# A change to a kernel

A Trainium2 kernel in Tile. Each change is traced through the code before it is run; then its result is given, and at the end why.

## The inputs

From the reference program:

~~~python
D_MODEL = 2048
BATCH = 1
SEQ = 256
DEPTH = 1
HEAD_DIM = 128
NSA_HEADS = 8
NSA_KV_HEADS = 2
SB_HEADS = 8
ROT_DIM = HEAD_DIM // 4
ROPE_THETA = 500000.0
CMP_LEN = 32
CMP_STRIDE = 16
SEL_LEN = 64
SEL_TOPN = 16
WINDOW = 512
FORCE_BONUS = 1000.0
QBLOCK = 128
SEL_QBLOCK = 32
MEM_LEN = 256
X_HEADS = 4
N_GROUPS = 4
EXPERTS_PER_GROUP = 8
N_EXPERTS = N_GROUPS * EXPERTS_PER_GROUP
D_EXPERT = 512
TOPK_IN_GROUP = 2
EPS = 1e-6
NSA_Q_W = NSA_HEADS * HEAD_DIM
NSA_KV_W = NSA_KV_HEADS * HEAD_DIM
SB_W = SB_HEADS * HEAD_DIM
X_W = X_HEADS * HEAD_DIM
IN_SIZES = (NSA_Q_W,) + (NSA_KV_W,) * 6 + (3 * NSA_HEADS, SB_W, SB_W, SB_W, D_MODEL, D_MODEL)
IN_WIDTH = sum(IN_SIZES)
kernel_name = "hybrid_nsa_stickbreak_hmoe_block"
~~~

## The kernel

This version passes the check below. Parts that the changes do not touch are left out, as marked.

~~~python
# ... lines 1 to 6 stand in the diff
import concourse.tile as tile
from concourse import mybir
from concourse._compat import with_exitstack
F32 = mybir.dt.float32
F32R = mybir.dt.float32r
BF = mybir.dt.bfloat16
I32 = mybir.dt.int32
AF = mybir.ActivationFunctionType
OP = mybir.AluOpType
AX = mybir.AxisListType
P = 128
D = 2048
T = 256
NEG = -1e30
EPS = 1e-6
SCALE = 128.0 ** -0.5
NE = 32
SL = 32
# ... lines 25 to 35 stand in the diff
        e = math.floor(math.log2(r)) - 5
        c = math.floor(r / 2.0 ** e) * 2.0 ** e
        parts.append(c)
        r -= c
    parts.append(r)
    return parts
_CST = {}
def _constants():
    p = np.arange(P)[:, None]
    c = np.arange(P)[None, :]
    parts = [
        ("ident", (p == c).astype(np.float32)),
        ("lneg", np.where(p >= c, -1.0, 0.0)),
        ("nones", np.full((P, P), -1.0)),
    ]
    parts.append(("vis", np.concatenate([(p >= 31).astype(np.float32), np.ones((P, 1))], 1)))
    parts.append(("iota", np.broadcast_to(np.arange(1, SL + 1), (P, SL))))
    inv = np.float32(500000.0) ** (-np.arange(16, dtype=np.float32) * np.float32(2.0 / 32))
    parts.append(("inv", np.broadcast_to(inv, (P, 16))))
    s = np.zeros((P, 32))
    s[np.arange(P), np.arange(P) % 32] = 1.0
    parts.append(("fold", s))
    parts.append(("desc", np.broadcast_to(64.0 - np.arange(8), (P, 8))))
    off = 0
    for n, a in parts:
        _CST[n] = (off, a.shape[1])
        off += a.shape[1]
    return np.ascontiguousarray(np.concatenate([a for _, a in parts], 1).astype(np.float32))
def _constants_bf():
    p = np.arange(P)[:, None]
    c = np.arange(P)[None, :]
    blk = np.arange(16)[None, :]
    parts = [p == c, np.where(c > p, NEG, 0.0), np.where(p >= c, NEG, 0.0), p < c, np.ones((P, P))]
    e, f = np.arange(8)[:, None], np.arange(8)[None, :]
    ahead = np.concatenate([f < e, f > e], 1).reshape(1, P)
    parts.append(np.broadcast_to(ahead, (P, P)))
    parts += [np.where((blk < 15) & (16 * blk + 31 <= p + i * P), 0.0, NEG) for i in range(2)]
    return np.ascontiguousarray(np.concatenate(parts, 1).astype(ml_dtypes.bfloat16))
_CST_ARRAY = _constants()
_CSTB_ARRAY = _constants_bf()
class Pump:
# ... lines 77 to 79 left out
    def add(self, gen, name=None):
        self.queue.append((gen, name))
    def now(self, gen, name=None):
        self.active.insert(0, (gen, name, True))
    def step(self):
        while self.queue and sum(not x[2] for x in self.active) < self.width:
            self.active.append((*self.queue.popleft(), False))
# ... lines 87 to 92 left out
    def until(self, *names):
        for _ in range(4000):
# ... lines 95 to 98 left out
    def wait(self, *names):
        while not all(n in self.done for n in names):
            yield
    def take(self, n=1):
        while self.banks < n:
            yield
        self.banks -= n
    def give(self, n=1):
        self.banks += n
@with_exitstack
def tile_block(ctx: ExitStack, tc: tile.TileContext, A, out, stop=None, dbg=None):
    nc = tc.nc
    mm = nc.tensor.matmul
    V, S = nc.vector, nc.scalar
    manual = ctx.enter_context(ExitStack())
    if MANUAL:
# ... lines 115 to 122 stand in the diff
    gap2 = ctx.enter_context(tc.tile_pool(name="gap2", bufs=1))
    gapr = ctx.enter_context(tc.tile_pool(name="gapr", bufs=1, side="right"))
    for pool, n in ((gap, 40), (gap2, 48), (gapr, 56)):
        pool.tile([P, n], F32, name="gap")
    att_stack, whl_stack = ExitStack(), ExitStack()
    att = att_stack.enter_context(tc.tile_pool(name="att", bufs=2))
    whl = whl_stack.enter_context(tc.tile_pool(name="whl", bufs=3, side="right"))
    pump = Pump(4)
    def a4(shape, dt, name):
        return big.tile(shape, dt, name=name, tag="a4")
    def wload(ap, pool=None):
        t = (pool or wpool).tile(list(ap.shape), F32, name="w", tag="w")
        nc.sync.dma_start(t, ap)
        return t
    def tap(name, ap):
        if dbg is not None and "d_" + name in dbg:
            nc.sync.dma_start(dbg["d_" + name], ap)
    def psum(tag, name="pt"):
        return ps.tile([P, 512], F32, name=name, tag=tag)
    def tok(i):
        return slice(i * P, (i + 1) * P)
    def split(hi, lo, src, scale=None):
        if scale is None:
            S.copy(hi, src)
            V.tensor_tensor(lo, src, hi.bitcast(F32), op=OP.subtract)
        else:
            S.activation(hi, src, AF.Copy, scale=scale)
            V.scalar_tensor_tensor(lo, src, scale, hi.bitcast(F32), op0=OP.mult, op1=OP.subtract)
    gains = cst.tile([P, 4, 16], F32, name="gains")
    ct = cst.tile([P, _CST_ARRAY.shape[1]], F32, name="ct")
    ctb = cst.tile([P, _CSTB_ARRAY.shape[1]], BF, name="ctb")
# ... lines 154 to 159 left out
    def load_small():
        nc.sync.dma_start(ct, A["cst"])
        nc.sync.dma_start(ctb, A["cstb"])
        nc.sync.dma_start(pos_i, A["pos"])
        nc.sync.dma_start(peT, A["peT"])
        nc.sync.dma_start(w2, A["w2"])
        nc.sync.dma_start(gw, A["w_g"])
        nc.sync.dma_start(wr, A["w_r"])
        nc.sync.dma_start(br, A["b_r"].to_broadcast([P, 36]))
    def C(n):
        o, w = _CST[n]
# ... lines 171 to 203 stand in the diff
    def k_steps(acc, q, L, last):
        for hh in range(2):
            wh, wl = next_half()
            hi, lo = L
            for jj in range(2):
                j = 2 * hh + jj
                for i in range(2):
                    mm(acc[i], hi[:, j, tok(i)], wh[:, jj], start=q + j == 0, stop=False)
                    mm(acc[i], hi[:, j, tok(i)], wl[:, jj], start=False, stop=False)
                    mm(acc[i], lo[:, j, tok(i)], wh[:, jj], start=False, stop=last and j == 3)
# ... lines 214 to 221 left out
    def slab(nq, L, finish, name, pre=None):
        if count[0] >= 2:
            pump.until(f"slab{count[0] - 2}")
        acc = [psum("acc", "acc") for _ in range(2)]
# ... lines 226 to 230 left out
    def rstd_of(ss, name, keep):
        v = sm.tile([P, 2], F32, name="rv")
        V.tensor_scalar(v, ss, 1.0 / D, EPS, op0=OP.mult, op1=OP.add)
        r = keep.tile([P, 2], F32, name=name)
        S.activation(r, v, AF.Sqrt)
        V.reciprocal(r, r)
        t = sm.tile([P, 2], F32, name="rt")
        V.tensor_tensor(t, r, r, op=OP.mult)
        V.tensor_tensor(t, t, v, op=OP.mult)
# ... lines 240 to 253 stand in the diff
        yield
        res[name] = rstd_of(s2, name, cst)
    R = {}
    identb, causb, strb, befb, oneb, aheadb = (ctb[:, x * P:x * P + P] for x in range(6))
    cmpb = ctb[:, 6 * P:].rearrange("p (i c) -> p i c", i=2)
# ... lines 259 to 271 stand in the diff
            V.scalar_tensor_tensor(ang, nrot, -float(c), ang, op0=OP.mult, op1=OP.add)
            yield
        V.tensor_scalar(ang, ang, 3.1415925, -3.1415925, op0=OP.min, op1=OP.max)
        S.activation(sinx[:, :, 16:32], ang, AF.Sin)
        V.tensor_scalar(sinx[:, :, 0:16], sinx[:, :, 16:32], -1.0, None, op0=OP.mult)
        S.activation(ang, ang, AF.Abs)
        V.tensor_scalar(ang, ang, -1.0, math.pi / 2, op0=OP.mult, op1=OP.add)
# ... lines 279 to 285 stand in the diff
        V.tensor_scalar(R["nrx"], R["rx"], -1.0, None, op0=OP.mult)
    def natural(acc, scale, n=512):
        nat = att.tile([P, 512], F32, name="nat")
        S.activation(nat[:, :n], acc, AF.Copy, scale=scale)
        return nat
    def rope(nat, i, nh):
        x = nat[:, :nh * P].rearrange("p (h d) -> p h d", h=nh)
# ... lines 293 to 300 left out
    def to_T(nat, n, dst, i):
        yield from pump.take()
        tp = psum("att", "tp")
        for x in range(n):
            nc.tensor.transpose(tp[:, tok(x)], nat[:, tok(x)], ident)
        yield
        V.tensor_copy(dst[:, :, tok(i)], tp[:, :n * P].rearrange("p (h t) -> p h t", h=n))
        pump.give()
    kvcT = a4([P, 4, T], F32, "kvcT")
    def fin_kvc(acc):
        yield from pump.wait("scales", "tables")
        for i in range(2):
            nat = natural(acc[i], R["rx"][:, i:i + 1])
            yield
            rope(nat, i, 2)
            yield
            yield from to_T(nat, 4, kvcT, i)
    kcT = cst.tile([P, 2, 16], F32, name="kcT")
    vc = cst.tile([16, 2, P], F32, name="vc")
    def compress():
        hid = []
        for b in range(2):
            xb = a4([P, 32, 32], F32, "xb")
# ... lines 324 to 366 left out
    def fin_kv(c):
        def fin(acc):
            yield from pump.wait("scales", "tables")
            for i in range(2):
                nat = natural(acc[i][:, :256], R["rx"][:, i:i + 1], 256)
# ... lines 372 to 379 left out
    def fin_T(dst, scale, roped):
        def fin(acc):
            for i in range(2):
                nat = natural(acc[i], R[scale][:, i:i + 1])
# ... lines 384 to 396 left out
    def head_gates():
        gs = a4([P, 16, 64], F32R, "gs")
# ... lines 399 to 407 left out
        gc = att.tile([64, T], F32, name="gc", bufs=1)
        S.copy(gc, gp[:64, :T])
        yield
        for i in range(2):
            mm(gp[:, 256 + 32 * i:288 + 32 * i], gc[:, tok(i)], C("fold")[:64], start=True, stop=True)
        yield
        for i in range(2):
            S.activation(gn[:, i], gp[:, 256 + 32 * i:280 + 32 * i], AF.Exp, scale=R["nrx"][:, i:i + 1])
        pump.give()
        V.tensor_scalar(gn, gn, 1.0, None, op0=OP.add)
        V.reciprocal(gn, gn)
    OA = [(a4([P, 4, T], F32R, "oh"), a4([P, 4, T], F32R, "ol")) for _ in range(2)]
    QN = [None, None]
    unit = {}
    def cmp_part(kv, i):
# ... lines 423 to 425 left out
        cp = psum("att", "cp")
        cv = cp[:, :64].rearrange("p (h c) -> p h c", h=4)
        for hh in range(4):
            mm(cv[:, hh], QN[kv][:, hh, tok(i)], kcT[:, kv], start=True, stop=False)
            mm(cv[:, hh], identb, cmpb[:, i], start=False, stop=True)
        yield
        m = sm.tile([P, 4], F32, name="cm")
        V.tensor_reduce(out=m, in_=cv, axis=AX.X, op=OP.max, negate=True)
        pc = sm.tile([P, 4, 16], F32, name="pc")
        V.tensor_tensor(pc, cv, m[:, :, None].to_broadcast([P, 4, 16]), op=OP.add)
        pump.give()
        S.activation(pc, pc, AF.Exp)
        yield
        den = sm.tile([P, 4], F32, name="cden")
        V.tensor_reduce(out=den, in_=pc, axis=AX.X, op=OP.add)
        V.reciprocal(den, den)
        gsel = gn[:, i].rearrange("p (h b) -> p h b", b=3)[:, h0:h0 + 4, 0]
        V.scalar_tensor_tensor(den, den, C("vis")[:, i:i + 1], gsel, op0=OP.mult, op1=OP.mult)
        V.tensor_tensor(pc, pc, den[:, :, None].to_broadcast([P, 4, 16]), op=OP.mult)
        yield
        yield from pump.take()
        pct = psum("att", "pct")
# ... lines 448 to 454 stand in the diff
    def sel_head(kv, i, hh):
        n, nb, h = (i + 1) * P, 2 * (i + 1), kv * 4 + hh
        qT = QN[kv]
        yield from pump.wait(f"q{kv}", "kv0", "kv1", "head_gates")
        if hh == 0:
            yield from pump.wait(("pv", kv - 1, i) if kv else "compress")
            unit[kv, i, "PT"] = att.tile([P, nb, 4, P], F32, name=f"PT{i}", tag=f"PT{i}", bufs=1)
        PT = unit[kv, i, "PT"]
        yield from pump.take()
        sp = psum("att", "sp")
        sv = sp[:, :2 * n].rearrange("p (b s) -> p b s", b=2)
        mm(sv, qT[:, hh, tok(i)], kswT[:, kv:4:2, :n], start=True, stop=False)
        mm(sv[:, :, i * P:], identb, causb[:, None, :].to_broadcast([P, 2, P]), start=False, stop=True)
        yield
        m = sm.tile([P, 2], F32, name="m")
        V.tensor_reduce(out=m, in_=sv, axis=AX.X, op=OP.max, negate=True)
        pn = att.tile([P, 2, T], F32, name="pn", bufs=3)
        den = sm.tile([P, 2], F32, name="den")
        for b in range(2):
            S.activation(pn[:, b, :n], sv[:, b], AF.Exp, bias=m[:, b:b + 1], accum_out=den[:, b:b + 1])
# ... lines 475 to 482 left out
        tp = psum("att", "tp")
        for x in range(nb):
            b, j = divmod(x, i + 1)
            nc.tensor.transpose(tp[:, tok(x)], pn[:, b, tok(j)], ident)
        yield
        S.copy(PT[:, :, hh], tp[:, :nb * P].rearrange("p (x t) -> p x t", x=nb))
        pump.give()
    def pv_part(kv, i):
        nb = 2 * (i + 1)
        yield from pump.wait(("cmp", kv, i), *((kv, i, hh) for hh in range(4)))
        yield from pump.take()
        PT = unit[kv, i, "PT"]
        o = psum("att", "o")
# ... lines 496 to 511 left out
    def sb_pair(g, pr):
# ... lines 513 to 517 left out
        if pr == 0:
            OB[g] = (a4([P, 4, T], F32R, "oh"), a4([P, 4, T], F32R, "ol"))
        Z, AT = [], []
        for x in range(2):
            hh = 2 * pr + x
            z = psum("att", "z")
            mm(z[:, 0:T], kT[:, hh, 0:P], qT[:, hh], start=True, stop=True, skip_group_check=True)
            mm(z[:, 0:P], identb, strb, start=False, stop=True, skip_group_check=True)
            mm(z[:, T:T + P], kT[:, hh, P:T], qT[:, hh, P:T], start=False, stop=True, skip_group_check=True)
            mm(z[:, T:T + P], identb, strb, start=False, stop=True, skip_group_check=True)
            Z.append(z)
        yield
        E = att.tile([P, 2, 384], F32, name="sbe", bufs=1)
        for x in range(2):
            S.activation(E[:, x], Z[x][:, :384], AF.Abs)
        yield
        S.activation(E, E, AF.Exp, scale=-1.0)
        yield
        S.activation(E, E, AF.Ln, bias=1.0)
# ... lines 537 to 544 left out
        for x in range(2):
            AT.append(att.tile([P, 384], F32, name="sba", tag="sba"))
            S.activation(AT[x], Z[x][:, :384], AF.Exp)
# ... lines 548 to 550 left out
        o = psum("att", "o")
        ov = o.rearrange("p (h t) -> p h t", h=2)
        for x in range(2):
            hh = 2 * pr + x
            mm(ov[:, x], v[:, 0, tok(hh)], AT[x][:, :T], start=True, stop=False, skip_group_check=True)
            mm(ov[:, x, P:], v[:, 1, tok(hh)], AT[x][:, T:], start=False, stop=True, skip_group_check=True)
        yield
        oh, ol = OB[g]
# ... lines 559 to 568 stand in the diff
            k = 4 * q + j
            split(L[q][0][:, j], L[q][1][:, j], t[:, j], gains[:, gi, k:k + 1])
            yield
    nc.sync.dma_start(gains, A["gains"])
    warm = sm.tile([P, 2], F32, name="rv")
    nc.gpsimd.memset(warm, 0.0)
    S.activation(warm, warm, AF.Square)
    zt = a4([P, 512], BF, "zt")
    nc.gpsimd.memset(zt, 0.0)
# ... lines 578 to 592 stand in the diff
        split(w0[n][0][:, jj], w0[n][1][:, jj], raw[0][:, j])
    halves[0], halves[1] = w0
    st["split"] = 2
    def x_rest():
        for q in range(1, 4):
            yield from xT_split(xt[q], q, 0, XL)
    first = [psum("acc", "acc") for _ in range(2)], [psum("att", "acc") for _ in range(2)]
    pump.banks -= 2
    pump.now(x_rest(), "x_rest")
    for q in every:
        while len(XL) <= q:
            pump.step()
        if q == 2:
# ... lines 606 to 612 stand in the diff
    evacuate(first[0], fin_kvc, "kvc")
    evacuate(first[1], fin_kv(0), "kv0")
    pump.add(compress(), "compress")
    pump.add(head_gates(), "head_gates")
    slab(4, XL, fin_kv(1), "kv1")
    for kv in range(2):
        QN[kv] = a4([P, 4, T], F32, "qT")
        slab(4, XL, fin_T(QN[kv], "rxs", True), f"q{kv}")
        add_nsa(kv)
    for g in range(2):
        KQV[g] = (a4([P, 4, T], F32, "kT"), a4([P, 4, T], F32, "qT"), a4([P, 2, 512], F32, "v"))
        slab(4, XL, fin_T(KQV[g][0], "rx", False), f"sk{g}")
        slab(4, XL, fin_T(KQV[g][1], "rxs", False), f"sq{g}")
        slab(4, XL, fin_nat(KQV[g][2], "rx"), f"sv{g}")
        for pr in range(2):
            pump.add(sb_pair(g, pr), ("sb", g, pr))
    def fin_gate(dst):
        def fin(acc):
            for i in range(2):
                S.activation(dst[:, i], acc[i], AF.Sigmoid, scale=R["rx"][:, i:i + 1])
# ... lines 633 to 635 left out
    for s in every:
        GA.append(a4([P, 2, 512], F32, "ga"))
# ... lines 638 to 645 left out
    for s in every:
# ... lines 647 to 649 left out
    def fin_yb(s, gb):
        def fin(acc):
            mh, ml = a4([P, 4, T], F32R, "mh"), a4([P, 4, T], F32R, "ml")
            ML.append((mh, ml))
            for i in range(2):
# ... lines 655 to 658 left out
                tp = psum("att", "tp")
# ... lines 660 to 666 left out
    for s in every:
        gb = a4([P, 2, 512], F32, "gb")
# ... lines 669 to 672 left out
    def squares(xr, ss, s, acc):
        for i in range(2):
            S.activation(acc[i], xr[:, i], AF.Square, accum_out=ss[:, i, s:s + 1])
    def turn(xr, pr):
        tp = psum("att", "tp").rearrange("p (a t) -> p a t", a=2)
        for a in range(2):
            for i in range(2):
                nc.tensor.transpose(tp[:, a, tok(i)], xr[:, i, tok(2 * pr + a)], ident)
        return tp
    def fin_o(s, xr):
        def fin(acc):
# ... lines 684 to 686 left out
            ch, cl = a4([P, 4, T], F32R, "ch"), a4([P, 4, T], F32R, "cl")
            for pr in range(2):
                yield from pump.take()
                tp = turn(xr, pr)
                yield
                for a in range(2):
                    j = 2 * pr + a
                    split(ch[:, j], cl[:, j], tp[:, a], gains[:, 1, 4 * s + j:4 * s + j + 1])
                pump.give()
            CL.append((ch, cl))
# ... lines 697 to 699 left out
    for s in every:
        xr = a4([P, 2, 512], F32, "x1")
        nc.gpsimd.dma_start(xr, A["x_slab"][s])
        X1.append(xr)
        slab(4, ML, fin_o(s, xr), f"o{s}", pre=pre_o if s == 0 else None)
# ... lines 705 to 719 stand in the diff
        yield
        r1 = rstd_of(s2, "r1", cst)
        R["r1s"] = cst.tile([P, 2], F32, name="r1s")
        V.tensor_scalar(R["r1s"], r1, SCALE, None, op0=OP.mult)
    def fin_cq(acc):
        yield from x_scale()
        yield from fin_T(qcT, "r1s", False)(acc)
    def fin_ck(acc):
        yield from pump.wait("mem")
        yield from fin_T(kmT, "rm", False)(acc)
    pump.add(mem_T(), "mem")
# ... lines 731 to 736 stand in the diff
        sp = psum("att", "sp").rearrange("p (i s) -> p i s", i=2)
        for i in range(2):
            mm(sp[:, i], qcT[:, hh, tok(i)], kmT[:, hh], start=True, stop=True)
        yield
        m = sm.tile([P, 2], F32, name="m")
        V.tensor_reduce(out=m, in_=sp, axis=AX.X, op=OP.max, negate=True)
        pn = att.tile([P, 2, T], F32, name="pn", bufs=3)
        den = sm.tile([P, 2], F32, name="den")
        for i in range(2):
            S.activation(pn[:, i], sp[:, i], AF.Exp, bias=m[:, i:i + 1], accum_out=den[:, i:i + 1])
# ... lines 747 to 753 left out
        tp = psum("att", "tp").rearrange("p (j t) -> p j t", j=2)
        for j in range(2):
            for i in range(2):
                nc.tensor.transpose(tp[:, j, tok(i)], pn[:, i, tok(j)], ident)
        yield
        if hh == 0:
            unit["x"] = att.tile([P, 4, 2, T], F32, name="PT1", tag="PT1", bufs=1)
        pT = unit["x"][:, hh]
        V.tensor_copy(pT, tp)
        pump.give()
        yield from pump.wait("cv")
        yield from pump.take()
        o = psum("att", "o")
        for j in range(2):
            mm(o[:, :T], vm[:, j, tok(hh)], pT[:, j], start=j == 0, stop=j == 1)
        yield
        split(OC[0][:, hh], OC[1][:, hh], o[:, :T])
        pump.give()
    pump.width = 3
    for hh in range(4):
        pump.add(cross(hh), ("x", hh))
    slab(4, MX, fin_nat(vm, "rm"), "cv")
    pump.until(*(("x", hh) for hh in range(4)))
    ss2 = cst.tile([P, 2, 4], F32, name="ss2")
    whole, parts = [slice(0, 512)], [slice(0, 256), slice(256, 512)]
    s2 = sm.tile([P, 2], F32, name="s2")
    V.tensor_scalar(s2, OC[0][:, 3, 0:2].bitcast(F32), 0.0, None, op0=OP.is_gt)
    S.activation(s2, s2, AF.Sqrt)
    pump.banks -= 1
    lp = psum("att", "lp")
    X2 = X1
    NT = []
    def logits(s):
        for j in range(4):
            k = 4 * s + j
            for i in range(2):
                mm(lp[:, i * 36:i * 36 + 36], NT[s][:, j, tok(i)], wr[:, k], start=k + i == 0, stop=k == 15,
                   skip_group_check=True)
    def fin_co(s):
        xr = X2[s]
        def fin(acc):
# ... lines 795 to 800 left out
            NT.append(a4([P, 4, T], F32, "nt"))
# ... lines 802 to 809 left out
                                gains[:, 3, 4 * s + 2 * pr:4 * s + 2 * pr + 2, None].to_broadcast([P, 2, T]), op=OP.mult)
            pump.give(2)
            if s < 3:
                squares(xr, ss2, s, acc)
            if s != 2:
# ... lines 815 to 828 stand in the diff
    s2 = sm.tile([P, 2], F32, name="s2")
    V.tensor_reduce(out=s2, in_=ss2, axis=AX.X, op=OP.add)
    r2 = rstd_of(s2, "r2", cst)
    def r_(shape, name):
        return rt.tile(shape, F32, name=name)
    def bc(ap, axis, shape):
        return ap.unsqueeze(axis).to_broadcast(shape)
# ... lines 836 to 838 left out
    wp = psum("acc", "wp")
    mm(wp[:36, :72], lg[:, 0], lg.rearrange("p i e -> p (i e)"), start=True, stop=True)
    for _ in range(WARM):
# ... lines 842 to 844 left out
        V.tensor_reduce(out=m, in_=src, axis=AX.X, op=OP.max)
        q = r_([P, 2, n], name + "q")
        V.tensor_tensor(q, src, bc(m, 2, [P, 2, n]), op=OP.is_equal)
        dsc = bc(C("desc")[:, :n], 1, [P, 2, n])
        V.tensor_tensor(q, q, dsc, op=OP.mult)
        f = r_([P, 2], name + "f")
        V.tensor_reduce(out=f, in_=q, axis=AX.X, op=OP.max)
        V.tensor_tensor(q, dsc, bc(f, 2, [P, 2, n]), op=OP.is_equal)
# ... lines 853 to 858 left out
    V.tensor_reduce(out=ein, in_=ein4.rearrange("p i g e -> p i e g"), axis=AX.X, op=OP.add)
    cmp = a4([P, 2, 8, 16], F32, "gs")
    for h, op in enumerate((OP.is_ge, OP.is_gt)):
# ... lines 862 to 864 left out
    V.tensor_reduce(out=place, in_=cmp, axis=AX.X, op=OP.add)
    sel = rt.tile([P, 2, 4, 8], BF, name="sel")
# ... lines 867 to 875 left out
    for _ in range(2):
        mm(wp, identb, ctb[:, :512], start=True, stop=True)
    slot = r_([P, 2, 32], "slot")
# ... lines 879 to 882 left out
    count_i = rt.tile([P, 32], I32, name="count_i")
    def combine():
        eg = r_([P, 2, 4], "eg")
        V.tensor_tensor(eg, lg[:, :, 0:4], bc(gm, 2, [P, 2, 4]), op=OP.subtract)
        S.activation(eg, eg, AF.Exp)
        pg = r_([P, 2], "pg")
        V.tensor_reduce(out=pg, in_=eg, axis=AX.X, op=OP.add)
        o1, o2, m1, w2e = r_([P, 2, 8], "o1"), r_([P, 2, 8], "o2"), r_([P, 2], "m1"), r_([P, 2], "w2e")
        V.tensor_scalar(o1, place, 0.0, None, op0=OP.is_equal)
        V.tensor_reduce(out=m1, in_=ein, axis=AX.X, op=OP.max)
        V.tensor_scalar(o2, place, 1.0, None, op0=OP.is_equal)
        V.tensor_tensor(ein, ein, o2, op=OP.mult)
        V.tensor_reduce(out=w2e, in_=ein, axis=AX.X, op=OP.add)
        V.tensor_tensor(w2e, w2e, m1, op=OP.subtract)
        S.activation(w2e, w2e, AF.Exp)
        w1e = r_([P, 2], "w1e")
        V.scalar_tensor_tensor(w1e, w2e, 1.0, pg, op0=OP.add, op1=OP.mult)
        V.reciprocal(w1e, w1e)
        V.tensor_tensor(w2e, w2e, w1e, op=OP.mult)
        V.tensor_tensor(o1, o1, bc(w1e, 2, [P, 2, 8]), op=OP.mult)
        V.tensor_tensor(o2, o2, bc(w2e, 2, [P, 2, 8]), op=OP.mult)
        V.tensor_tensor(o1, o1, o2, op=OP.add)
        V.tensor_tensor(comb4, bc(o1, 2, [P, 2, 4, 8]), og4, op=OP.mult)
        rk = psum("acc", "rk")
        for i in range(2):
            mm(rk[:, 64:96], oneb, sel[:, i], start=i == 0, stop=i == 1)
        V.tensor_copy(count_i, rk[:, 64:96])
        most = r_([P, 1], "most")
        V.tensor_reduce(out=most, in_=rk[:, 64:96], axis=AX.X, op=OP.max)
        V.tensor_copy(most_i, most)
    if stop == "front":
        combine()
        for s in every:
            nc.sync.dma_start(dbg["x2"][:, :, s], X2[s])
# ... lines 917 to 931 stand in the diff
        loaded[0] += 1
        if n in early:
            return early[n]
        if n in LATER:
# ... lines 936 to 945 stand in the diff
            XT[g] = ([], mo.tile([P, 2, 4, SL], F32, name="pg_", bufs=1))
            for i in range(2):
                for e in range(4):
                    V.tensor_scalar(XT[g][1][:, i, e], C("iota"), slot[:, i, 4 * g + e:4 * g + e + 1],
                                    r2[:, i:i + 1], op0=OP.is_equal, op1=OP.mult)
        L, pg_ = XT[g]
        if u % 2 == 0:
            L.append(a4([P, 8, P], F32, "xt"))
        gp = psum("att", "gx").rearrange("p (a t) -> p a t", a=4)
        for a in range(4):
            for i in range(2):
                mm(gp[:, a], X2[u][:, i, tok(a)], pg_[:, i].rearrange("p e s -> p (e s)"), start=i == 0, stop=i == 1)
        V.tensor_tensor(L[u // 2][:, 4 * (u % 2):4 * (u % 2) + 4], gp,
                        gains[:, 3, 4 * u:4 * u + 4, None].to_broadcast([P, 4, P]), op=OP.mult)
    def scatter(g, pT, ds, s, c):
        if len(YS) == s:
            YS.append(a4([P, 2, 512], F32, "y"))
        for i in range(2):
            yp = psum("att", "yp")[:, c]
            for x in range(2):
                mm(yp, pT[:, i], ds[:, x], start=x == 0, stop=x == 1)
            V.tensor_tensor(YS[s][:, i, c], (X2 if g == 0 else YS)[s][:, i, c], yp, op=OP.add)
# ... lines 968 to 971 left out
    def final_gains():
        rows = [a4([1, 1024], F32, "gs") for _ in range(2)]
        for h in range(2):
            nc.gpsimd.dma_start(rows[h], A["g_final"][:, h * 1024:(h + 1) * 1024])
        for h in range(2):
            GF.append(a4([P, 2, 512], F32, "gf"))
            for x in range(2):
                gp = psum("att", "gp")
                mm(gp, C("nones")[0:1], rows[h][:, x * 512:(x + 1) * 512], start=True, stop=True)
                S.activation(GF[h][:, x], gp, AF.Copy, scale=-1.0)
        YG.extend(a4([P, 2, 512], F32, "yg") for _ in every)
    def measure(s, c):
        col = 4 if c.start else s
        for i in range(2):
            junk = psum("att", "junk")
            S.activation(junk[:, c], YS[s][:, i, c], AF.Square, accum_out=ss3[:, i, col:col + 1])
        for i in range(2):
            nc.gpsimd.tensor_tensor(YG[s][:, i, c], YS[s][:, i, c], GF[s // 2][:, s % 2, c], op=OP.mult)
    def placing(g):
        pcm = mo.tile([P, 2, 4, SL], F32, name="pcm", bufs=1)
# ... lines 992 to 996 left out
        tq = psum("att", "tq")
        for i in range(2):
            nc.tensor.transpose(tq[:, tok(i)], pcm[:, i].rearrange("p e s -> p (e s)"), ident)
        pT = mo.tile([P, 2, P], F32R, name="pT")
        V.tensor_scalar(pT.rearrange("p a b -> p (a b)"), tq[:, :T], 0.0, None, op0=OP.is_gt)
        cw = mo.tile([P, 1], F32, name="cw")
        V.tensor_reduce(out=cw, in_=tq[:, :T], axis=AX.X, op=OP.add)
        return pT, cw
    pend = deque()
    for g in range(NG):
        last = g == NG - 1
        if g == NG - 2:
            final_gains()
        H = []
        for y in range(2):
            gu = psum("acc", "gu")
# ... lines 1013 to 1024 stand in the diff
            if y == 0:
                gs2 = a4([P, 2, 512], F32, "gs")
            gs = gs2[:, y]
            S.copy(gs, gu)
            if y == 0:
# ... lines 1030 to 1032 left out
            tp = psum("att", "tp").rearrange("p (f e a s) -> p f e a s", f=4, e=2, a=2)
            for f in range(4):
                nc.tensor.transpose(tp[:, f].rearrange("p e a s -> p (e a s)"), gs[:, tok(f)], ident)
            h = mo.tile([P, 4, 2, SL], F32, name="h", bufs=3)
            S.activation(h, tp[:, :, :, 0], AF.Silu)
            V.tensor_tensor(h, h, tp[:, :, :, 1], op=OP.mult)
            H.append(h)
        if last:
# ... lines 1041 to 1047 stand in the diff
                    mm(dd[SL * e:SL * e + SL], H[e // 2][:, f, e % 2], wd[e](f), start=f == 0, stop=f == 3)
            if not last and c.start == 0:
                gather_unit(g + 1, s)
            ds = a4([P, 2, 512], F32R, "ds")[:, :, c]
            split(ds[:, 0], ds[:, 1], dd, cw)
            pend.append((g, pT, ds, s, c))
            if s:
                scatter(*pend.popleft())
    scatter(*pend.popleft())
    manual.close()
    full = nc.values_load(most_i[0:1, 0:1], min_val=0, max_val=T)
    with tc.If(full > SL):
        over = mo.tile([P, 2, 32], F32, name="over")
# ... lines 1061 to 1067 stand in the diff
        for q in range(4):
            xt = a4([P, 4, T], F32, "xt")
            for j in range(4):
                gp = psum("att", "gx")
                for i in range(2):
# ... lines 1073 to 1109 stand in the diff
        S.activation(tmp, ss3[:, :, 4], AF.Sqrt)
    s2 = sm.tile([P, 2], F32, name="s2")
    V.tensor_reduce(out=s2, in_=ss3, axis=AX.X, op=OP.add)
    r3 = rstd_of(s2, "r3", rt)
    for s in every:
        V.tensor_scalar(YG[s][:, 0], YG[s][:, 0], r3[:, 0:1], None, op0=OP.mult)
        S.activation(YG[s][:, 1], YG[s][:, 1], AF.Copy, scale=r3[:, 1:2])
        nc.sync.dma_start(out[:, :, s * 512:(s + 1) * 512].rearrange("i p c -> p i c"), YG[s])
_IN_ORDER = [1024, 1536, 0, 512, 2048, 3608, 2584, 4632, 4120, 3096, 5144] + [5656 + 512 * s for s in range(8)]
def layout(inputs):
    f = {k: np.asarray(v) for k, v in inputs.items()}
    cc = np.ascontiguousarray
    def slabs(w, cols):
# ... lines 1123 to 1153 stand in the diff
    return A
def kernel(**inputs):
# ... lines 1156 to 1162 stand in the diff
    with tile.TileContext(nc) as tc:
        tile_block(tc, A, out)
    r = _run(nc, [{"in_" + n: a for n, a in arrays.items()}], core_ids=[0])
    return r.results[0]["out"].reshape(1, T, D)
~~~

## The check

Each version is built for the chip and then run in the instruction-level simulator with its race detector on. The run must end, and the outputs must be finite and agree with the reference within bounds. A version can fail by a data race, a semaphore race, a deadlock, NaN or inf, wrong values, a read of memory that it has not written, or a refusal by the build. The simulator fills memory that was never written with NaN and refuses most reads of bytes that still belong to an earlier tile. Tile gives a tile its slot at its first write; tiles of one tag take their slots in the order in which the code first writes them, while other ready work may be reordered; a deadlock over slots is found when the kernel is built.

## Change 1, to the kernel above

~~~diff
--- before.py
+++ after.py
@@ -1,6 +1,7 @@
 import math
 from collections import deque
 from contextlib import ExitStack
+from functools import partial
 import ml_dtypes
 import numpy as np
 import concourse.bass as bass
@@ -25,11 +26,9 @@
 NG = NE // 4
 TWO_PI_PARTS = 6
 MANUAL = False
-LENT = 4
-EXTRA = 0
 WARM = 9
 WARM0 = 9
-LATER = (17, 19, 21)
+LATER = (9,)
 def _pi_parts():
     r, parts = 2.0 * math.pi, []
     for _ in range(TWO_PI_PARTS - 1):
@@ -115,8 +114,8 @@
         manual.enter_context(tc.manual_schedule())
     cst = ctx.enter_context(tc.tile_pool(name="cst", bufs=1))
     gap = ctx.enter_context(tc.tile_pool(name="gap", bufs=1))
-    big = ctx.enter_context(tc.tile_pool(name="big", bufs=20))
-    wpool = ctx.enter_context(tc.tile_pool(name="wpool", bufs=6))
+    big = ctx.enter_context(tc.tile_pool(name="big", bufs=21))
+    wpool = ctx.enter_context(tc.tile_pool(name="wpool", bufs=4))
     ps = ctx.enter_context(tc.tile_pool(name="ps", bufs=4, space=bass.MemoryType.PSUM))
     sm = ctx.enter_context(tc.tile_pool(name="sm", bufs=4))
     rt = ctx.enter_context(tc.tile_pool(name="rt", bufs=1))
@@ -171,33 +170,26 @@
         return ct[:, o:o + w]
     ident = C("ident")
     every = range(4)
-    order = [A["w_in"][s, q] for q in every for s in range(2)]
-    order += [A["w_in"][s, q] for s in (4, 2, 3, 5, 6, 7, 8, 9, 10, 11, 12, 13, 14) for q in every]
-    order += [A["w_bra"][s, q] for s in every for q in range(2)]
-    for s in every:
-        order += [A["w_in"][15 + s, q] for q in every] + [A["w_brb"][s, q] for q in range(2)]
-    order += [A["w_o"][s, q] for s in every for q in every]
-    for n in ("w_cq", "w_ck", "w_cv"):
-        order += [A[n][q] for q in every]
-    order += [A["w_co"][s] for s in every]
+    nchunks = 2 * A["dense"].shape[0]
     st = {"used": 0, "split": 0}
     halves, raw = {}, {}
     def split_next():
         n = st["split"]
-        if n >= 2 * len(order):
+        if n >= 2 * nchunks:
             return
         st["split"] += 1
         c, hh = divmod(n, 2)
-        if c not in raw:
-            raw[c] = wload(order[c])
+        if c // 2 not in raw:
+            raw[c // 2] = wload(A["dense"][c // 2])
         wh = whl.tile([P, 2, 512], F32R, name="wh")
         wl = whl.tile([P, 2, 512], F32R, name="wl")
-        split(wh, wl, raw[c][:, 2 * hh:2 * hh + 2])
+        j = 4 * (c % 2) + 2 * hh
+        split(wh, wl, raw[c // 2][:, j:j + 2])
         halves[n] = (wh, wl)
     def next_half():
         n = st["used"]
         st["used"] += 1
-        while st["split"] <= n + 2 and st["split"] < 2 * len(order):
+        while st["split"] <= n + 2 and st["split"] < 2 * nchunks:
             split_next()
         return halves.pop(n)
     count = [0]
@@ -240,14 +232,14 @@
         V.tensor_scalar(t, t, -0.5, 1.5, op0=OP.mult, op1=OP.add)
         V.tensor_tensor(r, r, t, op=OP.mult)
         return r
-    def row_stats(tiles, name, res, key):
+    def row_stats(name, res, key):
         ss = sm.tile([P, 2, 2], F32, name="ss")
+        rows = wload(A[key])
+        yield
         for h in range(2):
-            tiles.append(wload(A[key][h]))
-            yield
-            for i in range(2):
-                junk = att.tile([P, 1024], BF, name="junk", bufs=1)
-                S.activation(junk, tiles[h][:, i], AF.Square, accum_out=ss[:, i, h:h + 1])
+            for i in range(2):
+                junk = att.tile([P, 1024], BF, name="junk", tag="nat")
+                S.activation(junk, rows[:, h, i], AF.Square, accum_out=ss[:, i, h:h + 1])
                 yield
         s2 = sm.tile([P, 2], F32, name="s2")
         V.tensor_reduce(out=s2, in_=ss, axis=AX.X, op=OP.add)
@@ -259,13 +251,13 @@
     cosx = cst.tile([P, 2, 32], F32, name="cosx")
     sinx = cst.tile([P, 2, 32], F32, name="sinx")
     def tables():
-        pos_f = sm.tile([P, 2], F32, name="pos_f")
+        pos_f = sm.tile([P, 2], F32, name="pos_f", bufs=1)
         V.tensor_copy(pos_f, pos_i)
-        ang = sm.tile([P, 2, 16], F32, name="ang")
+        ang = sm.tile([P, 2, 16], F32, name="ang", bufs=1)
         for i in range(2):
             V.tensor_scalar(ang[:, i], C("inv"), pos_f[:, i:i + 1], None, op0=OP.mult)
         yield
-        nrot = sm.tile([P, 2, 16], F32, name="nrot")
+        nrot = sm.tile([P, 2, 16], F32, name="nrot", bufs=1)
         V.tensor_scalar(nrot, ang, 1.0 / (2.0 * math.pi), None, op0=OP.mult)
         V.tensor_scalar(nrot, nrot, 12582912.0, 12582912.0, op0=OP.add, op1=OP.subtract)
         for c in _pi_parts():
@@ -279,7 +271,7 @@
         S.activation(cosx[:, :, 0:16], ang, AF.Sin)
         V.tensor_copy(cosx[:, :, 16:32], cosx[:, :, 0:16])
     def scales():
-        yield from row_stats(R["x_rows"], "rx", R, "x_nat")
+        yield from row_stats("rx", R, "x_nat")
         R["rxs"] = cst.tile([P, 2], F32, name="rxs")
         V.tensor_scalar(R["rxs"], R["rx"], SCALE, None, op0=OP.mult)
         R["nrx"] = cst.tile([P, 2], F32, name="nrx")
@@ -448,7 +440,7 @@
         for hh in range(4):
             nc.tensor.transpose(pct[:16, tok(hh)], pc[:, hh], ident)
         yield
-        pcT = att.tile([16, 512], F32, name="pcT")
+        pcT = att.tile([16, 512], F32, name="pcT", bufs=1)
         V.tensor_copy(pcT, pct[:16])
         pump.give()
         unit[kv, i, "pcT"] = pcT
@@ -559,10 +551,6 @@
         split(oh[:, 2 * pr:2 * pr + 2], ol[:, 2 * pr:2 * pr + 2], ov)
         pump.give()
     XL = []
-    def xT_tile(key, q):
-        t = wpool.tile([P, 4, T], F32, name="w", tag="w")
-        nc.sync.dma_start(t, A[key][q])
-        return t
     def xT_split(t, q, gi, L):
         L.append((a4([P, 4, T], F32R, "xhi"), a4([P, 4, T], F32R, "xlo")))
         for j in range(4):
@@ -578,15 +566,13 @@
     wp = psum("acc", "wp")
     for _ in range(WARM0):
         mm(wp, zt[:, :P], zt, start=True, stop=True)
-    xt = [wpool.tile([P, 4, T], F32, name="w", tag="w")]
-    raw[0] = wpool.tile([P, 4, 512], F32, name="w", tag="w")
-    for a, b, c in ((0, 0, 2), (1, 0, 1), (1, 1, 2), (0, 2, 4), (1, 2, 4)):
-        nc.sync.dma_start((raw[0] if a else xt[0])[:, b:c], (order[0] if a else A["xT"][0])[:, b:c])
-    for q in range(4):
-        if q:
-            xt.append(xT_tile("xT", q))
-            raw[2 * q] = wload(order[2 * q])
-        raw[2 * q + 1] = wload(order[2 * q + 1])
+    xt = [a4([P, 4, T], F32, "xt") for _ in every]
+    raw[0] = wpool.tile([P, 8, 512], F32, name="w", tag="w")
+    for a, b, c in ((0, 0, 2), (1, 0, 1), (1, 1, 2), (0, 2, 4), (1, 2, 4), (1, 4, 8)):
+        nc.sync.dma_start((raw[0] if a else xt[0])[:, b:c], (A["dense"] if a else A["xT"])[0][:, b:c])
+    for q in range(1, 4):
+        nc.sync.dma_start(xt[q], A["xT"][q])
+        raw[q] = wload(A["dense"][q])
     w0 = [(whl.tile([P, 2, 512], F32R, name="wh"), whl.tile([P, 2, 512], F32R, name="wl")) for _ in range(2)]
     for j, _ in enumerate(xT_split(xt[0], 0, 0, XL)):
         n, jj = divmod(j, 2)
@@ -606,7 +592,6 @@
             load_small()
             pump.now(tables(), "tables")
         if q == 1:
-            R["x_rows"] = []
             pump.now(scales(), "scales")
         for acc in first:
             k_steps(acc, q, XL[q], q == 3)
@@ -705,15 +690,11 @@
     MX, kmT, vm = [], a4([P, 4, T], F32, "kmT"), a4([P, 2, 512], F32, "vm")
     qcT = a4([P, 4, T], F32, "qcT")
     def mem_T():
-        nxt = xT_tile("memT", 0)
+        mt = wload(A["memT"])
         for q in range(4):
-            cur = nxt
-            if q < 3:
-                nxt = xT_tile("memT", q + 1)
-            yield from xT_split(cur, q, 2, MX)
+            yield from xT_split(mt[:, q], q, 2, MX)
             pump.done.add(f"mx{q}")
-        R["m_rows"] = []
-        yield from row_stats(R["m_rows"], "rm", R, "mem_nat")
+        yield from row_stats("rm", R, "mem_nat")
     def x_scale():
         s2 = sm.tile([P, 2], F32, name="s2")
         V.tensor_reduce(out=s2, in_=ss1, axis=AX.X, op=OP.add)
@@ -731,6 +712,14 @@
     slab(4, CL, fin_cq, "cq", pre=lambda q: pump.until(f"o{q}"))
     slab(4, MX, fin_ck, "ck", pre=lambda q: pump.until(f"mx{q}"))
     OC = (a4([P, 4, T], F32R, "oh"), a4([P, 4, T], F32R, "ol"))
+    early = {}
+    def lent(ap):
+        wt = [[a4([P, 2, 512], F32, "wa") for _ in range(2)] for _ in range(2)]
+        for a in range(2):
+            for h in range(2):
+                nc.sync.dma_start(wt[a][h], ap[:, a, 2 * h:2 * h + 2])
+        return lambda a, j: wt[a][j // 2][:, j % 2]
+    early[6] = lent(A["w_gu"][0, 3])
     def cross(hh):
         yield from pump.wait("cq", "ck")
         yield from pump.take()
@@ -815,14 +804,9 @@
                 yield
                 logits(s)
         return fin
-    early = {}
-    def lent(ap):
-        wt = [a4([P, 2, 512], F32, "wa") for _ in range(2)]
-        for h in range(2):
-            nc.sync.dma_start(wt[h], ap[:, 2 * h:2 * h + 2])
-        return lambda j: wt[j // 2][:, j % 2]
-    for n in range(16 - LENT, 16):
-        early[n] = lent(A[("w_eg", "w_eu")[n % 2]][n // 2 % 2, n // 4])
+    att_stack.close()
+    wleft = ctx.enter_context(tc.tile_pool(name="wleft", bufs=2))
+    early[7] = lent(A["w_gu"][1, 3])
     for s in every:
         slab(1, [OC], fin_co(s), f"co{s}")
     pump.until(*(f"co{s}" for s in every))
@@ -917,15 +901,12 @@
         nc.sync.dma_start(dbg["lg"], lg)
         nc.sync.dma_start(dbg["comb"], comb)
         nc.sync.dma_start(dbg["slot"], slot)
-        att_stack.close()
         whl_stack.close()
         return
-    att_stack.close()
     whl_stack.close()
-    wleft = ctx.enter_context(tc.tile_pool(name="wleft", bufs=4))
-    mo = ctx.enter_context(tc.tile_pool(name="mo", bufs=2))
-    wright = ctx.enter_context(tc.tile_pool(name="wright", bufs=3, side="right"))
-    slots = [wpool] * 6 + [wleft] * 4 + [wright] * 3 + [None] * EXTRA
+    wright = ctx.enter_context(tc.tile_pool(name="wright", bufs=1, side="right"))
+    mo = ctx.enter_context(tc.tile_pool(name="mo", bufs=2, side="right"))
+    slots = [wpool] * 2 + [wleft] * 2 + [wpool] * 2 + [wright]
     loaded, taken = [0], [0]
     def wnext(ap):
         n = loaded[0]
@@ -936,10 +917,8 @@
             return lent(ap)
         p = slots[taken[0] % len(slots)]
         taken[0] += 1
-        if p is None:
-            return lent(ap)
         t = wload(ap, p)
-        return lambda j: t[:, j]
+        return lambda a, j: t[:, a, j]
     XT, YS = {}, []
     def gather_unit(g, u):
         if u == 0:
@@ -1013,12 +992,12 @@
             for q in every:
                 if g == 0 and y == 0:
                     gather_unit(0, q)
-                w = [wnext(A[key][4 * g + 2 * y + x, q]) for x in range(2) for key in ("w_eg", "w_eu")]
+                w = [wnext(A["w_gu"][4 * g + 2 * y + x, q]) for x in range(2)]
                 for j in range(4):
                     k = 4 * q + j
                     for b in range(4):
                         e = 2 * y + b // 2
-                        mm(gu[SL * b:SL * b + SL], XT[g][0][k // 8][:, k % 8, SL * e:SL * e + SL], w[b](j),
+                        mm(gu[SL * b:SL * b + SL], XT[g][0][k // 8][:, k % 8, SL * e:SL * e + SL], w[b // 2](b % 2, j),
                            start=k == 0, stop=k == 15)
                 if pend:
                     scatter(*pend.popleft())
@@ -1041,7 +1020,12 @@
             V.tensor_scalar(ss3[:, 0, 0:1], H[1][:, 0, 0, 0:1], 0.0, None, op0=OP.is_gt)
             S.activation(ss3[:, 1, 0:1], ss3[:, 0, 0:1], AF.Sqrt)
         for s, c in ((s, c) for s in every for c in (parts if last and s == 3 else whole)):
-            wd = [wnext(A["w_ed"][4 * g + e, s][:, :, c]) for e in range(4)]
+            if last and s == 3:
+                wl4 = wnext(A["w_dl"][c.start // 256])
+                wd = [partial(wl4, e) for e in range(4)]
+            else:
+                w2e = [wnext(A["w_dn"][2 * g + y, s]) for y in range(2)]
+                wd = [partial(w2e[e // 2], e % 2) for e in range(4)]
             dd = psum("acc", "dd")[:, c]
             for f in range(4):
                 for e in range(4):
@@ -1061,7 +1045,7 @@
         V.tensor_scalar(over, slot, float(SL), None, op0=OP.is_gt)
         V.tensor_tensor(over, over, comb, op=OP.mult)
         dg = mo.tile([P, 2, P], F32, name="pT")
-        tmp = mo.tile([P, 2], F32, name="co")
+        tmp = mo.tile([P, 2], F32, name="tmp", bufs=1)
         for i in range(2):
             V.tensor_scalar(dg[:, i], ident, r2[:, i:i + 1], None, op0=OP.mult)
         XA = []
@@ -1073,37 +1057,43 @@
                     mm(gp[:, tok(i)], X2[q][:, i, tok(j)], dg[:, i], start=True, stop=True)
                 S.activation(xt[:, j], gp[:, :T], AF.Copy, scale=gains[:, 3, 4 * q + j:4 * q + j + 1])
             XA.append(xt)
-        with tc.For_i(0, NE, 1) as e:
-            here = nc.values_load(count_i[0:1, bass.ds(e, 1)], min_val=0, max_val=T)
-            with tc.If(here > SL):
-                co = mo.tile([P, 2], F32, name="co")
-                for i in range(2):
-                    V.tensor_copy(co[:, i:i + 1], over[:, i, bass.ds(e, 1)])
-                gu = [psum("acc", "gu") for _ in range(4)]
-                for q in range(4):
-                    for b, key in enumerate(("w_eg", "w_eu")):
+        pairs = count_i.rearrange("p (z x) -> p z x", x=2)
+        over2 = over.rearrange("p i (z x) -> p i z x", x=2)
+        gu2 = A["w_gu"].rearrange("(z x) q p k j c -> z x q p (k j) c", x=2)
+        dn2 = A["w_dn"].rearrange("z s p x f c -> z x s p f c")
+        for x in range(2):
+            with tc.For_i(0, NE // 2, 1) as z:
+                here = nc.values_load(pairs[0:1, bass.ds(z, 1), x], min_val=0, max_val=T)
+                with tc.If(here > SL):
+                    co = mo.tile([P, 2], F32, name="co")
+                    for i in range(2):
+                        V.tensor_copy(co[:, i:i + 1], over2[:, i, bass.ds(z, 1), x])
+                    gu = [psum("acc", "gu") for _ in range(4)]
+                    for q in range(4):
+                        w = wpool.tile([P, 8, 512], F32, name="w", tag="w")
+                        nc.sync.dma_start(w, gu2[bass.ds(z, 1), x, q].rearrange("o p j c -> (o p) j c"))
+                        for b in range(2):
+                            for j in range(4):
+                                for i in range(2):
+                                    mm(gu[2 * b + i], XA[q][:, j, tok(i)], w[:, 4 * b + j],
+                                       start=q + j == 0, stop=q + j == 6)
+                    GS, HT = a4([P, 2, 512], F32, "gs"), a4([P, 2, 512], F32, "ds")
+                    for i in range(2):
+                        gs = GS[:, i]
+                        S.activation(gs, gu[i], AF.Silu)
+                        V.scalar_tensor_tensor(gs, gu[2 + i], co[:, i:i + 1], gs, op0=OP.mult, op1=OP.mult)
+                        tp = psum("att", "tp")
+                        for f in range(4):
+                            nc.tensor.transpose(tp[:, tok(f)], gs[:, tok(f)], ident)
+                        V.tensor_copy(HT[:, i], tp)
+                    for s in every:
                         w = wpool.tile([P, 4, 512], F32, name="w", tag="w")
-                        nc.sync.dma_start(w, A[key][bass.ds(e, 1), q].rearrange("o p j c -> (o p) j c"))
-                        for j in range(4):
-                            for i in range(2):
-                                mm(gu[2 * b + i], XA[q][:, j, tok(i)], w[:, j], start=q + j == 0, stop=q + j == 6)
-                GS, HT = a4([P, 2, 512], F32, "gs"), a4([P, 2, 512], F32, "ds")
-                for i in range(2):
-                    gs = GS[:, i]
-                    S.activation(gs, gu[i], AF.Silu)
-                    V.scalar_tensor_tensor(gs, gu[2 + i], co[:, i:i + 1], gs, op0=OP.mult, op1=OP.mult)
-                    tp = psum("att", "tp")
-                    for f in range(4):
-                        nc.tensor.transpose(tp[:, tok(f)], gs[:, tok(f)], ident)
-                    V.tensor_copy(HT[:, i], tp)
-                for s in every:
-                    w = wpool.tile([P, 4, 512], F32, name="w", tag="w")
-                    nc.sync.dma_start(w, A["w_ed"][bass.ds(e, 1), s].rearrange("o p f c -> (o p) f c"))
-                    for i in range(2):
-                        yp = psum("att", "yp")
-                        for f in range(4):
-                            mm(yp, HT[:, i, tok(f)], w[:, f], start=f == 0, stop=f == 3)
-                        V.tensor_tensor(YS[s][:, i], YS[s][:, i], yp, op=OP.add)
+                        nc.sync.dma_start(w, dn2[bass.ds(z, 1), x, s].rearrange("o p f c -> (o p) f c"))
+                        for i in range(2):
+                            yp = psum("att", "yp")
+                            for f in range(4):
+                                mm(yp, HT[:, i, tok(f)], w[:, f], start=f == 0, stop=f == 3)
+                            V.tensor_tensor(YS[s][:, i], YS[s][:, i], yp, op=OP.add)
         for s in every:
             for c in parts if s == 3 else whole:
                 measure(s, c)
@@ -1123,31 +1113,40 @@
         k = w.shape[0] // 512
         return np.stack([cc(w[:, c:c + 512].reshape(k, 4, P, 512).transpose(0, 2, 1, 3)) for c in cols])
     def halves(x):
-        return cc(x.reshape(2, P, 2, 1024).transpose(2, 1, 0, 3))
+        return cc(x.reshape(2, P, 2, 1024).transpose(1, 2, 0, 3))
     def tr(x):
         return cc(x.T.reshape(4, 4, P, T).transpose(0, 2, 1, 3))
     x, mem, w_in = f["x"][0], f["mem"][0], f["w_in"][0]
     every = range(0, D, 512)
+    w_in, w_bra, w_brb, w_o = (slabs(w, c) for w, c in (
+        (w_in, _IN_ORDER), (f["w_br_nsa"][0], every), (f["w_br_sb"][0], every), (f["w_o"][0], every)))
+    cq, ck, cv = (slabs(f[n][0], [0])[0] for n in ("w_cq", "w_ck", "w_cv"))
+    co = slabs(f["w_co"][0], every)
+    order = [w_in[s, q] for q in range(4) for s in range(2)]
+    order += [w_in[s, q] for s in (4, 2, 3, 5, 6, 7, 8, 9, 10, 11, 12, 13, 14) for q in range(4)]
+    order += [w_bra[s, q] for s in range(4) for q in range(2)]
+    for s in range(4):
+        order += [w_in[15 + s, q] for q in range(4)] + [w_brb[s, q] for q in range(2)]
+    order += [w[s, q] for w in (w_o,) for s in range(4) for q in range(4)]
+    order += [w[q] for w in (cq, ck, cv) for q in range(4)] + [co[s, 0] for s in range(4)]
+    dense = np.stack([np.concatenate(order[n:n + 2], 1) for n in range(0, len(order), 2)])
+    eg, eu, ed = f["w_eg"][0].reshape(NE, D, 512), f["w_eu"][0].reshape(NE, D, 512), f["w_ed"][0].reshape(NE, 512, D)
     A = {
-        "xT": tr(x), "memT": tr(mem), "x_nat": halves(x), "mem_nat": halves(mem),
+        "xT": tr(x), "memT": cc(tr(mem).transpose(1, 0, 2, 3)), "x_nat": halves(x), "mem_nat": halves(mem),
         "x_slab": cc(x.reshape(2, P, 4, 512).transpose(2, 1, 0, 3)),
         "pos": cc(f["positions"].reshape(2, P).T.astype(np.int32)),
         "gains": cc(np.stack([f[n][0].reshape(16, P).T for n in ("g_mix", "g_cross", "g_mem", "g_moe")], 1)),
-        "w_in": slabs(w_in, _IN_ORDER),
-        "w_g": cc(w_in[:, 2560:2584].reshape(16, P, 24).transpose(1, 0, 2)),
+        "dense": dense,
+        "w_g": cc(f["w_in"][0][:, 2560:2584].reshape(16, P, 24).transpose(1, 0, 2)),
         "peT": cc(np.stack([f["cmp_pe_k"][0].T, f["cmp_pe_v"][0].T], 1)),
         "w1": cc(np.stack([f[n][0].reshape(2, 16, P, P).transpose(0, 2, 1, 3)
                            for n in ("cmp_w1_k", "cmp_w1_v")])),
         "w2": cc(np.stack([f["cmp_w2_k"][0], f["cmp_w2_v"][0]], 1)),
-        "w_bra": slabs(f["w_br_nsa"][0], every), "w_brb": slabs(f["w_br_sb"][0], every),
-        "w_o": slabs(f["w_o"][0], every),
-        "w_cq": slabs(f["w_cq"][0], [0])[0], "w_ck": slabs(f["w_ck"][0], [0])[0], "w_cv": slabs(f["w_cv"][0], [0])[0],
-        "w_co": slabs(f["w_co"][0], every)[:, 0],
         "w_r": cc(np.concatenate([f["w_rg"][0], f["w_re"][0]], 1).reshape(16, P, 36).transpose(1, 0, 2)),
         "b_r": cc(np.concatenate([f["b_rg"][0], f["b_re"][0]])[None]),
-        "w_eg": cc(f["w_eg"][0].reshape(NE, 4, 4, P, 512).transpose(0, 1, 3, 2, 4)),
-        "w_eu": cc(f["w_eu"][0].reshape(NE, 4, 4, P, 512).transpose(0, 1, 3, 2, 4)),
-        "w_ed": cc(f["w_ed"][0].reshape(NE, 4, P, 4, 512).transpose(0, 3, 2, 1, 4)),
+        "w_gu": cc(np.stack([eg, eu], 1).reshape(NE, 2, 4, 4, P, 512).transpose(0, 2, 4, 1, 3, 5)),
+        "w_dn": cc(ed.reshape(NE // 2, 2, 4, P, 4, 512).transpose(0, 4, 3, 1, 2, 5)),
+        "w_dl": cc(ed[NE - 4:, :, 1536:].reshape(4, 4, P, 2, 256).transpose(3, 2, 0, 1, 4)),
         "g_final": cc(f["g_final"][None]),
         "cst": _CST_ARRAY, "cstb": _CSTB_ARRAY,
     }
@@ -1156,7 +1155,7 @@
     import concourse.bacc as _bacc
     from concourse.bass_utils import run_bass_kernel_spmd as _run
     arrays = layout(inputs)
-    nc = _bacc.Bacc("TRN2", target_bir_lowering=False, num_devices=1)
+    nc = _bacc.Bacc("TRN2", target_bir_lowering=False, num_devices=1, dynamic_dma_scratch_size=2048)
     A = {n: nc.dram_tensor("in_" + n, a.shape, mybir.dt.from_np(a.dtype), kind="ExternalInput").ap()
          for n, a in arrays.items()}
     out = nc.dram_tensor("out", (2, P, D), F32, kind="ExternalOutput").ap()
~~~

### Trace

1. Hunks in order.
- Imports `partial`; `LENT` and `EXTRA` go; `LATER = (9,)`.
- `big` 20→21 bufs, `wpool` 6→4; tag "w" tiles grow from 8 KiB to 16 KiB per partition.
- `split_next` reads pairs of chunks from `A["dense"]`.
- `row_stats` makes one load [P,2,2,1024]; `junk` joins tag "nat".
- `pos_f`, `ang`, `nrot`, `pcT` get bufs=1.
- `xt` moves to tag "a4"; `raw[0..3]` are [P,8,512].
- `mem_T` makes one load.
- `lent` takes four a4 tiles; `early[6]` precedes `cross`, `early[7]` precedes the `co` slabs.
- `att_stack.close()` and `wleft` (2 bufs) move ahead of the `co` slabs; `wright` 1 buf; `mo` goes right.
- Expert loads use `w_gu`, `w_dn`, `w_dl`; `tmp` gets its own tag; the overflow loop splits by `x`.
- New layouts; `dynamic_dma_scratch_size=2048`.

2. Dense indexing. Chunk count: 8+52+8+24+16+12+4 = 124, so 62 pairs and `nchunks` = 124. The new `order` repeats the old sequence. Half n=0: c=0, j=0. n=3: c=1, hh=1, j=6, `raw[0][:, 6:8]`. n=247: c=123, raw[61], j=6. Concatenation on axis 1 puts chunk 2m in 0:4 and 2m+1 in 4:8. The start-up DMAs cover `raw[0]` 0:1, 1:2, 2:4, 4:8 and `xt[0]` 0:2, 2:4, so every column read is written.

3. Slots of "w" at start. `raw[0..3]` fill all four. At q==1 `scales` loads `rows`, a fifth, which needs `raw[0]` released. `w0` consumed halves 0 and 1. `next_half` at n=0 splits half 2, at n=1 half 3, both inside q=0. So `raw[0]`'s last reader is written before the `rows` load and depends on nothing later. `raw[4]` comes at half 16, triggered at n=14 in q=3, after `raw[1]` was finished at n=5. `load_small` is written after `rows` on sync, at most a delay and not a cycle.

4. Slots of "w" in the cross phase. `mt` is held over 16 splits while `cq` walks raw pairs. Live together: `mt` or `rows`, plus at most two raw tiles, since lookahead is three halves. That is within 4. `xT_split(mt[:, q])` reads `t[:, j]`, shape [P,T]; `memT` is transposed to [P,q,j,T], which matches.

5. `halves` now gives axes (p, h, i, c), and `rows[:, h, i]` matches. `junk` is 2 KiB of bf16, the size of `nat`, write-only, and its reader-free slot releases after its own activation. A `nat` tile allocated meanwhile has two slots to rotate through.

6. bufs=1 tiles. `tables` runs once, one tile per tag. `pcT` is different: `cmp_part` runs four times and the reader is `pv_part`, which waits on `sel_head` results. The second `V.tensor_copy(pcT, ...)` needs the first `pv_part`'s matmuls, and holds a PSUM bank meanwhile. Whether `cmp_part(kv,1)` is written before `pv_part(kv,0)` depends on the wait at lines 423 to 425 and on `add_nsa`, which are left out. Tile may reorder other ready work, and `sel_head` needs other "att" banks. The risk is in the "att" PSUM tag: `pct` held, with `o` written later and no other bank free. The printed lines neither show nor exclude this.

7. Slots of "a4" (21). At `early[6]`, live: X1 4, MX 8, `kmT`, `vm`, `qcT` 3, OC 2, giving 17; CL was last read by `cq`. Four `wa` tiles make 21, exactly full, as was intended by raising the count. `vm` and OC are first written later, when only those 21 compete. At `early[7]`: MX, `kmT`, `vm`, `qcT` are dead, so X 4, OC 2, wa 8, NT 4 = 18. In the expert phase: X2 4, wa 8, XT 2, then `lent` at n=9 adds 4 after `early[6]` or alongside it, 18, plus `gs` and `cmp`. Later YS 4, GF 2, YG 4, XT 4, `gs`, `ds` fit once the lent tiles die. At start, `xt` 4, XL 8, `zt`, `kvcT` are far below 21.

8. `early` indices. With g=0, y=0, n = 2q+x, so q=3 gives n=6 for expert 0 and n=7 for expert 1: `A["w_gu"][0,3]` and `[1,3]` agree. `w_gu` has axes (e,q,p,k,j,c). `w[b // 2](b % 2, j)` picks expert x=b//2 and gate or up by b%2, the old order of `w[b]`. `lent` returns `wt[a][j//2][:, j%2]`, loaded from `ap[:, a, 2h:2h+2]`, consistent. n=9 is a `w_gu` load of the same shape.

9. Down weights. `w_dn` has axes (z,s,p,x,f,c); `2*g+y` is pair z, so e=2y+x gives expert 4g+e. `w_dl` is (half,p,e,f,256) over columns 1536 onward; `c.start // 256` is 0 or 1 and `t[:, e, f]` is [P,256], as `dd[:, c]`. For `wl4`, n is near the end, neither early nor in `LATER`. The local name `w2e` lives in `tile_block`, separate from `combine`'s own.

10. Slot ring: wpool 4, wleft 2, wright 1, matching the pools. At most two tiles are needed together, so each successor waits only on earlier matmuls.

11. SBUF. Early: big 84 KiB + wpool 64 = 148, against 80 + 48 = 128, so +20 KiB. Savings: `junk` 2 KiB, `pcT` 2 KiB, `sm` about 0.9 KiB, net +15.1 KiB. The Trainium skill (SBUF — State Buffer) puts the descriptor scratch at 16 KiB of 224; at 2048 bytes it returns 14 KiB. Net need is about 1.1 KiB more than before. `att` was about 33 KiB: nat 4, gc 1, PT 4+8, pn 6, sbe 3, sba 3, pcT 2, plus unseen tiles, so `wleft` at 32 KiB sits in its place. `whl` is 24 KiB, refilled by `wright` 16 and `mo` near 5. The `cst`, `rt` and hidden sizes are left out, so the total cannot be formed; 148 + 33 + 24 = 205 leaves 17 KiB of 222 for them.

12. Earlier close of `att`. `fin_co` and the routing lines printed use `psum("att")` as a tag of `ps`, and `a4`, `sm`, `rt`, not the pool. `pump.until(("x", hh))` precedes the close. Reuse by `wleft` waits on releases.

13. Smaller scratch. The Trainium skill (DMA: Bandwidth & Descriptors) places the GpSimd descriptor rings there. Users are `x_slab` loads, 128 runs each, and the `g_final` rows. 16-byte descriptors over 16 partitions of 2 KiB give 2048 for the 16 partitions together, enough for one such load.

14. Overflow branch. `pairs[0:1, ds(z,1), x]` and `over2` select expert 2z+x; `gu2` merges (k j), so `w[:, 4*b+j]` is right; `dn2` yields [P,4,512] with 8 KiB runs. `tmp` previously shared "co" and now has its own tag.

15. Weighing. No index or layout fault was found. Possible faults, in order: SBUF space within about a KiB of the old margin (refusal), then a slot cycle from `pcT` at one buffer or the exactly full "a4" count (deadlock). None is certain from the printed lines. The riskiest new access is the `early[6]` load, closed by `bufs=21` against 21 live tiles. The forecast is a pass.

Verdict before the run: it passes the check (chance of passing: 62 in 100).

### Result

The version passed the check.

## Why change 1 passed

A near version deadlocked:

~~~text
DeadlockException: Deadlock detected!
Tile gs_9276 (needed by I-9170, BassTileLoopBlock from kernel.py::1064) is waiting for a slot of tag 'a4' of pool 'big' (bufs=21); only 18 of that tag's slots are held (by gf_8293, gf_8300, x1_4356, x1_4512, x1_4672, x1_4832, xt_9102, xt_9119, xt_9136, xt_9153, y_6312, y_6356, y_6399, y_6429, yg_8307, yg_8308, yg_8309, yg_8310), but this control-flow block can't start until as many are free as its body uses.
If the tiles on a line above must be live at the same time, raise bufs= for their tag or give some of them another tag.
  line 1162, in kernel: with tile.TileContext(nc) as tc:
~~~

From that version to this one:

~~~diff
--- before.py
+++ after.py
@@ -1046,5 +1046,5 @@
         V.tensor_tensor(over, over, comb, op=OP.mult)
         dg = mo.tile([P, 2, P], F32, name="pT")
-        tmp = mo.tile([P, 2], F32, name="co")
+        tmp = mo.tile([P, 2], F32, name="tmp", bufs=1)
         for i in range(2):
             V.tensor_scalar(dg[:, i], ident, r2[:, i:i + 1], None, op0=OP.mult)
@@ -1062,6 +1062,6 @@
         gu2 = A["w_gu"].rearrange("(z x) q p k j c -> z x q p (k j) c", x=2)
         dn2 = A["w_dn"].rearrange("z s p x f c -> z x s p f c")
-        with tc.For_i(0, NE // 2, 1) as z:
-            for x in range(2):
+        for x in range(2):
+            with tc.For_i(0, NE // 2, 1) as z:
                 here = nc.values_load(pairs[0:1, bass.ds(z, 1), x], min_val=0, max_val=T)
                 with tc.If(here > SL):
~~~

The near version failed at the rewritten overflow loop, over tag "a4" in pool `big`. The deciding rule comes from the message: a control-flow block "can't start until as many are free as its body uses".

The message lists 18 held slots: gf 2, x1 4, xt 4, y 4, yg 4. With `bufs=21`, 3 are free.

Each expert's code allocates `GS, HT = a4([P, 2, 512], F32, "gs"), a4([P, 2, 512], F32, "ds")`, two tiles. In the near version `for x in range(2):` stood inside `with tc.For_i(0, NE // 2, 1) as z:`, so one body held both copies: 4 tiles against 3 free. The message does not print the 4; it follows from the code. `gs_9276` waited for a slot and the `BassTileLoopBlock` never started.

This version puts `for x in range(2):` outside. That gives two loops in sequence, each body using 2 tiles, and 18 + 2 = 20 fits in 21. The other line that differs moves `tmp` to its own tag in pool `mo`; it takes no "a4" slot, and the message does not name that pool.

The same `GS, HT` line stands in the earlier passing kernel. There it was protected by one expert per body in `tc.For_i(0, NE, 1)`, likely 18 + 2 against `bufs=20`. Behaviour on the chip: not run.

The trace in hindsight. The outcome was reached without the deciding count. Step 14 checked the overflow loop's indices but not its "a4" slots (18 held, 2 per body, 21 bufs), and step 7 stopped before that block. Steps 2, 8 and 9 correctly closed the layouts. Step 15 ranked `early[6]` riskiest rather than the loop nesting.

Step 11 is false in "`mo` near 5": `pg_` 1, `pcm` 1, `pT` 2 and `h` 3 already make 7 KiB. Its listed `att` tiles sum to 31 KiB, so its 33 includes a guess for the unseen ones.

Step 7's "exactly full" is also too high. It counts `OC` beside all of MX, but `cross` first writes `OC` after `pump.wait("cv")`, when the `cv` slab has read MX for the last time. Those 21 tiles are not all live at once.

Steps 6, 11 and 12 rested on left-out lines. Step 13's list of GpSimd DMA users covers the printed lines only, and its ring capacity assumes that `dynamic_dma_scratch_size` counts bytes per partition.

The pass settles SBUF space, `pcT` at one buffer and the "a4" slots at `early[6]` for the build and simulator.

To carry over. When a change unrolls work inside a `tc.For_i` body or moves a Python loop across it, count the tiles of each tag that the whole body allocates. Where tiles of the tag that the body does not use stay held across the block, as x1, gf and yg do here, that count must not exceed `bufs` minus all the tiles of the tag held across it.
